# A change to a kernel

A Trainium2 kernel in raw Bass. Each change is traced through the code before it is run; then its result is given, and at the end why.

## The inputs

From the reference program:

~~~python
D_MODEL = 1024
BATCH = 1
SEQ = 256
DEPTH = 2
A_HEADS = 8
A_HEAD_DIM = 64
A_ROT_DIM = A_HEAD_DIM // 4
A_WIDTH = A_HEADS * A_HEAD_DIM
MOBA_BLOCK = 256
MOBA_TOPK = 3
MOBA_Q_CHUNK = 16
B_HEADS = 8
B_NOPE_DIM = 64
B_ROPE_DIM = 32
B_QK_DIM = B_NOPE_DIM + B_ROPE_DIM
B_V_DIM = 64
B_WIDTH = B_HEADS * B_V_DIM
B_Q_RANK = 384
B_KV_RANK = 256
ATTN_Q_BLOCK = 128
ROPE_THETA = 500000.0
N_BRANCH = 2
EPS = 1e-6
NEG = -1e30
D_FF = 2816
N_EXPERTS = 8
EXPERT_TOPK = 2
N_DENSE = (DEPTH + 1) // 2
N_MOE = DEPTH // 2
IN_SPLITS = (A_WIDTH, A_WIDTH, A_WIDTH, B_Q_RANK, B_KV_RANK, B_ROPE_DIM, N_BRANCH * D_MODEL)
IN_WIDTH = sum(IN_SPLITS)
SPLIT_IDX = tuple(int(v) for v in np.cumsum(IN_SPLITS)[:-1])
kernel_name = "hybrid_moba_mla_gated_moe_block"
_drawn_inputs = setup_inputs
def setup_inputs(seed: int = 0) -> dict:
    key = jax.random.key(seed)
    ks = jax.random.split(key, 24)
    f32 = jnp.float32
    def w(k, shape, fan_in):
        return jax.random.normal(k, shape, f32) * (fan_in ** -0.5)
    def g(k, shape):
        return 1.0 + 0.1 * jax.random.normal(k, shape, f32)
    return {
        "x": jax.random.normal(ks[0], (BATCH, SEQ, D_MODEL), f32),
        "attn_norm": g(ks[1], (DEPTH, D_MODEL)),
        "w_in": w(ks[2], (DEPTH, D_MODEL, IN_WIDTH), D_MODEL),
        "moba_q_norm": g(ks[3], (DEPTH, A_HEAD_DIM)),
        "moba_k_norm": g(ks[4], (DEPTH, A_HEAD_DIM)),
        "mla_cq_norm": g(ks[5], (DEPTH, B_Q_RANK)),
        "w_uq": w(ks[6], (DEPTH, B_Q_RANK, B_HEADS * B_QK_DIM), B_Q_RANK),
        "mla_ckv_norm": g(ks[7], (DEPTH, B_KV_RANK)),
        "w_ukv": w(ks[8], (DEPTH, B_KV_RANK, B_HEADS * (B_NOPE_DIM + B_V_DIM)), B_KV_RANK),
        "mla_q_norm": g(ks[9], (DEPTH, B_QK_DIM)),
        "mla_k_norm": g(ks[10], (DEPTH, B_QK_DIM)),
        "w_branch_a": w(ks[11], (DEPTH, A_WIDTH, D_MODEL), A_WIDTH),
        "w_branch_b": w(ks[12], (DEPTH, B_WIDTH, D_MODEL), B_WIDTH),
        "w_out": w(ks[13], (DEPTH, D_MODEL, D_MODEL), D_MODEL),
        "ffn_norm": g(ks[14], (DEPTH, D_MODEL)),
        "dense_w_gate_up": w(ks[15], (N_DENSE, D_MODEL, 2 * D_FF), D_MODEL),
        "dense_w_down": w(ks[16], (N_DENSE, D_FF, D_MODEL), D_FF),
        "router_w": w(ks[17], (N_MOE, D_MODEL, N_EXPERTS), D_MODEL),
        "expert_w_gate_up": w(ks[18], (N_MOE, N_EXPERTS, D_MODEL, 2 * D_FF), D_MODEL),
        "expert_w_down": w(ks[19], (N_MOE, N_EXPERTS, D_FF, D_MODEL), D_FF),
    }
def setup_inputs(seed=0):
    import zlib
    import numpy as np
    out = dict(_drawn_inputs(seed))
    spreads = {}
    factors = {}
    for name, (base, spread) in spreads.items():
        noise = np.random.default_rng([zlib.crc32(name.encode()), seed]).standard_normal(out[name].shape)
        drawn = base * np.exp(spread * noise) if base else spread * noise
        out[name] = __import__('jax').numpy.asarray(drawn.astype(out[name].dtype))
    for name, factor in factors.items():
        out[name] = (out[name] * factor).astype(out[name].dtype)
    return out
~~~

## The kernel

This version passes the check below. Parts that the changes do not touch are left out, as marked.

~~~python
import math
from contextlib import ExitStack
import numpy as np
import concourse.bass as bass
from concourse import mybir
F32 = mybir.dt.float32
F32R = mybir.dt.float32r
I32 = mybir.dt.int32
BF16 = mybir.dt.bfloat16
ALU = mybir.AluOpType
ACT = mybir.ActivationFunctionType
AX_X = mybir.AxisListType.X
P = 128
D = 1024
T = 256
NT = T // P
DT = D // P
# ... lines 18 to 31 left out
NEXP, TOPK = 8, 2
CAP = 96
PASSES = -(-T // CAP)
# ... lines 35 to 46 left out
B_PIECES = {k: slice((0, 4, 6)[k - 2], (4, 6, 8)[k - 2]) if k < 5 else slice(0) for k in range(2, 16)}
STRIPS = 4
STRIP = P // STRIPS
GROUPS = CAP // STRIP
GROUPS_OF = (3, 3, 3, 3, 3, 2, 2, 2)
G_BEFORE = tuple(sum(GROUPS_OF[:i]) for i in range(NEXP + 1))
LATE_LESS = G_BEFORE[NEXP] - GROUPS * NEXP
LEAST = STRIP * min(GROUPS_OF)
SLOT0 = (0, LEAST, T - CAP)
WIDE = [i for i in range(1, NEXP) if GROUPS_OF[i] == GROUPS]
RANK_OF = {i: r for r, i in enumerate(WIDE + [i for i in range(1, NEXP) if i not in WIDE])}
assert GROUPS_OF[0] == GROUPS and LEAST == CAP - STRIP and SLOT0[1] + CAP >= SLOT0[2]
KT_E = D // P
PIECES = 2
PIECE = DFF // STRIPS // PIECES
KT_D = PIECE // STRIP
QUARTER = D // STRIPS
E_UNIT = STRIPS * 2 * PIECE
E_BLOCKS = E_UNIT // QUARTER
DN_UNITS = KT_D * STRIPS // E_BLOCKS
PER_ITEM = PIECES * (KT_E + DN_UNITS)
SLOTS = 12
assert KT_D * STRIP == PIECE and E_BLOCKS * DN_UNITS == KT_D * STRIPS
def gu_no(i, c, b):
# ... lines 71 to 75 left out
def packed_experts(gate_up, down):
    e = gate_up.shape[0]
    g = gate_up.reshape(e, STRIPS, KT_E, STRIP, 2, STRIPS, PIECES, PIECE).transpose(0, 6, 2, 1, 3, 5, 4, 7)
    d = down.reshape(e, STRIPS, PIECES, KT_D, STRIP, STRIPS, QUARTER).transpose(0, 2, 3, 5, 1, 4, 6)
    d = d.reshape(e, PIECES, DN_UNITS, E_BLOCKS, P, QUARTER).transpose(0, 1, 2, 4, 3, 5)
    return np.ascontiguousarray(np.concatenate([g.reshape(e, -1, P, E_UNIT), d.reshape(e, -1, P, E_UNIT)], 1))
def ordinary(i):
    return isinstance(i, int) and i < NEXP
def groups_of(i):
    return GROUPS_OF[i] if ordinary(i) else GROUPS
def groups_before(i):
    return G_BEFORE[i] if ordinary(i) else i * GROUPS + LATE_LESS
def y_place(i, g):
    last = groups_of(i) - 1
    return (7, 0) if g == last else (6, g * QUARTER)
def stage_no(i, c, g):
    if ordinary(i):
        return 2 * G_BEFORE[i] + GROUPS_OF[i] * c + g + 1
    return i * (2 * GROUPS) + (2 * LATE_LESS + GROUPS * c + g + 1)
def stage_ahead(i, c, g):
    if c:
        return stage_no(i, 0, g)
    if ordinary(i):
        return stage_no(i - 1, 1, min(g, GROUPS_OF[i - 1] - 1))
    return i * (2 * GROUPS) + 2 * LATE_LESS
# ... lines 101 to 130 left out
def late_no(i, at, more=0):
# ... lines 132 to 161 left out
        both = lambda a, b: np.concatenate([a, b], 1).reshape(NT, P, rot).transpose(1, 0, 2).reshape(P, NT * rot)
# ... lines 163 to 171 left out
        self.bank, self.fill, self.free, self.done = bank, fill, free, done
# ... lines 173 to 175 left out
    def use(self, bank, evacs=1, fills=1):
# ... lines 177 to 183 left out
def trunk(nc, a, out, h_rows):
# ... lines 185 to 200 left out
        for half in range(2):
# ... lines 202 to 216 left out
                tile["gate", l, k // 4, k % 2] = banks.use(4 + k % 2)
# ... lines 218 to 221 left out
        for half in range(2):
# ... lines 223 to 225 left out
        for t, half in MERGES:
# ... lines 227 to 235 left out
        for half in range(2):
# ... lines 237 to 255 left out
    with ExitStack() as ctx:
        def sb(name, shape, dt=F32):
            return ctx.enter_context(nc.sbuf_tensor(name, shape, dt))
        def sem(name):
            return ctx.enter_context(nc.semaphore(name))
# ... lines 261 to 263 left out
        def over(name, shape, at, dt=F32R):
            return nc.alloc_sbuf_tensor_at(name, shape, dt, offset=at)
        ps = [ctx.enter_context(nc.psum_tensor(f"ps{b}", [P, 512], F32)) for b in range(8)]
        x = sb("x_res", [P, NT, D])
        h = sb("h_scaled", [P, NT, D])
        hT_at, hT_hi = placed("hT_hi", [P, DT, T], F32R)
# ... lines 270 to 279 left out
        MIX_COLS = 20224
        mix_at, mix = placed("mix", [P, MIX_COLS])
# ... lines 282 to 305 left out
        def part(n):
            top[0] += n
            return top[0] - n
# ... lines 309 to 311 left out
        gate = mix[:, o_gate:o_gate + 2 * NT * D].rearrange("p (t c) -> p t c", t=NT)
        sq = [mix[:, o_gate + w * NT * HEADS * B_DIM:o_gate + (w + 1) * NT * HEADS * B_DIM] for w in range(2)]
        o_qka = part(2 * NT * WIDTH)
        qk_a = mix[:, o_qka:o_qka + 2 * NT * WIDTH].rearrange("p (w t c) -> p w t c", w=2, t=NT)
        warm = mix[:, o_qka:o_qka + T].bitcast(BF16)
        o_v = part(2 * NT * WIDTH)
        v = mix[:, o_v:o_v + 2 * NT * WIDTH].rearrange("p (b t c) -> p b t c", b=2, t=NT)
        o_qkb = part(2 * NT * HEADS * B_DIM)
        qk_b = mix[:, o_qkb:o_qkb + 2 * NT * HEADS * B_DIM].rearrange("p (w t c) -> p w t c", w=2, t=NT)
        o_ta = part(4 * 4 * P)
        qkT_a = mix[:, o_ta:o_ta + 4 * 4 * P].rearrange("p (g c) -> p g c", g=4)
        prod = mix[:, o_ta:o_ta + 4 * 512].rearrange("p (t b c) -> p t b c", t=NT, b=2)
        o_tb = part(HEADS * 4 * P)
        qkT_b = mix[:, o_tb:o_tb + HEADS * 4 * P].rearrange("p (g c) -> p g c", g=HEADS)
        assert top[0] <= MIX_COLS, top[0]
        lowT = [over(f"lowT_{n}", [P, 5, T], mix_at + 4 * (o_tb + 5 * T * j)) for j, n in enumerate(("hi", "lo"))]
        yT = [over(f"yT_{n}", [P, DT, T], mix_at + 4 * o_) for n, o_ in (("hi", o_qka), ("lo", o_low))]
        merged = [over(f"merged_{n}", [P, DT, T], mix_at + 4 * (o_tb + DT * T * j)) for j, n in enumerate(("hi", "lo"))]
# ... lines 330 to 333 left out
        pT = mix[:, o_low + 2 * NT * WIDTH:o_low + 2 * NT * WIDTH + 2 * 3 * P].rearrange("p (b c) -> p b c", b=2)
        top[0] = 0
        o = part(NT * 512)
        d_act = mix[:, o:o + NT * 512].rearrange("p (t c) -> p t c", t=NT)
        o = part(NT * 512)
        d_hid = mix[:, o:o + NT * 512].rearrange("p (t c) -> p t c", t=NT)
        d_hidT = [[over(f"d_hidT{b}_{n}", [P, 4, T], mix_at + 4 * part(4 * T)) for n in ("hi", "lo")] for b in range(2)]
        top[0] = 0
        hidT_1_at = part(GROUPS * PIECE)
        o = part(NT * CAP)
        sel = mix[:, o:o + NT * CAP].rearrange("p (t c) -> p t c", t=NT)
        o = part(NT * STRIP)
        meta_w = mix[:, o:o + NT * STRIP].rearrange("p (t c) -> p t c", t=NT)
        o = part(CAP)
        meta_T = mix[:, o:o + CAP]
        o = part(6 * (ITEMS + 2))
# ... lines 350 to 357 stand in the diff
        r128 = [mix[:, o + 128 * j:o + 128 * j + 128].rearrange("p (t e j) -> p t e j", t=NT, e=NEXP) for j in range(2)]
        first_hot = mix[:, o:o + NT * CAP].rearrange("p (t c) -> p t c", t=NT)
        o = part(NEXP * 3)
        counts, ranks, window = (mix[:, o + NEXP * j:o + NEXP * (j + 1)] for j in range(3))
        r49 = [mix[:, o_r128 + 64 * j:o_r128 + 64 * j + 49].rearrange("p (e j) -> p e j", e=NEXP - 1) for j in range(2)]
        o = part(16)
# ... lines 364 to 386 stand in the diff
        first_hi_ready = sem("first_hi_ready")
        first_split = sem("first_split")
        used = sem("used")
        filled = [sem(f"bank{b}_filled") for b in range(8)]
# ... lines 391 to 436 left out
        hid_done = sem("hid_done")
# ... lines 438 to 442 left out
        eT_set = sem("eT_set")
        ffn_col_in = sem("ffn_col_in")
        g_row_in = sem("g_row_in")
        router_set = sem("router_set")
# ... lines 447 to 452 stand in the diff
        meta_now = sem("meta_now")
# ... lines 454 to 460 stand in the diff
        items_known = sem("items_known")
        order_known = sem("order_known")
        first_sel = sem("first_sel")
        warm_set = sem("warm_set")
# ... lines 465 to 467 left out
        def view(b, *shape):
            n = math.prod(shape)
            flat = ps[b][:, 0:n]
            return flat if len(shape) == 1 else flat.rearrange("p (a c) -> p a c", a=shape[0])
# ... lines 472 to 489 left out
        def _(sp):
            def rows(ap):
                return ap.rearrange("(k p) c -> p k c", p=P)
            def beside(ap, piece, g):
                (lo, hi), at = BESIDE[piece], FF_AT[FF - 1] + g * DFF
                return rows(ap[lo * P:hi * P, at:at + FF_W[FF - 1]])
# ... lines 496 to 521 left out
            def load_x(t):
                sp.dma_start(x[:, t, :], a["x"][0, t * P:(t + 1) * P, :]).then_inc(x_in[t], 16)
            def load_constants():
                sp.dma_start(cst[:, P:], a["consts"][:, P:]).then_inc(const_in, 16)
                at = 0
                for w, n in (("moba_q_norm", A_DIM), ("moba_k_norm", A_DIM), ("mla_q_norm", B_DIM), ("mla_k_norm", B_DIM)):
                    sp.dma_start(g_heads[:, :, at:at + n], a[w].partition_broadcast(P)).then_inc(heads_in, 16)
                    at += n
                sp.dma_start(ffn_col[:, :], a["ffn_cols"]).then_inc(ffn_col_in, 16)
                sp.dma_start(router[:, :, :], a["router_w"][0].rearrange("(k p) e -> p k e", p=P)).then_inc(router_in, 16)
            sp.dma_start(cst[:, 0:P], a["consts"][:, 0:P]).then_inc(ident_in, 16)
            load_x(0)
            for u, (kind, x0, x1, _) in enumerate(UNITS):
# ... lines 535 to 539 left out
                if u >= RAW:
                    sp.wait_ge(split, u - RAW + 1)
                if kind == "gu" and x0 == FF - 1:
                    for g in range(2):
                        sp.dma_start(one_of_two(raw[r], x1, g), beside(a["dense_w_gate_up"][0], x1, g)).then_inc(raw_in[r], 16)
                else:
                    k, c, src = source(kind, x0, x1)
                    sp.dma_start(raw[r][:, 0:k * c].rearrange("p (k c) -> p k c", k=k), rows(src)).then_inc(raw_in[r], 16)
            def filled_(*key):
                t_ = tile[key]
                sp.wait_ge(filled[t_.bank], t_.fill)
            def first_free(n):
# ... lines 552 to 557 left out
                elif n in (2, 3):
                    sp.wait_ge(split, NU + n - 3)
                elif n == 4:
                    t_ = tile["mT", DEPTH - 1, 1, 1]
                    sp.wait_ge(drained[t_.bank], t_.done)
                    sp.dma_start(g_row, a["ffn_norm"][DEPTH - 1].partition_broadcast(P)).then_inc(g_row_in, 16)
                elif n == 6:
                    sp.wait_ge(used, used_count[U["wo", DEPTH - 1, 1]])
                elif n == 9:
                    filled_("wo", DEPTH - 1, 1, 1)
            def load(n, e, place):
                if n < SLOTS:
                    first_free(n)
                else:
                    sp.wait_ge(e_used, n + 1 - SLOTS)
                sp.dma_start(units[n % SLOTS][:, :], a["experts"][e, place]).then_inc(unit_in[n % SLOTS], 16)
# ... lines 574 to 583 left out
            sp.wait_ge(order_known, 1)
            for i in range(1, NEXP):
                ahead, expert = expert, sp.value_load(order[0:1, RANK_OF[i]:RANK_OF[i] + 1], min_val=1, max_val=NEXP - 1)
# ... lines 587 to 591 left out
            def load_late(i, e):
                for at in range(PER_ITEM):
                    sp.wait_ge(e_used, late_no(i, at, 1 - SLOTS))
                    sp.dma_start(units[at % SLOTS][:, :], a["experts"][e, at]).then_inc(unit_in[at % SLOTS], 16)
            sp.wait_ge(items_known, 1)
            last = sp.value_load(last_item[0:1, 0:1], min_val=NEXP - 1, max_val=ITEMS - 1)
            with sp.If(last > NEXP - 1):
                for k in range(1, PASSES):
# ... lines 600 to 605 stand in the diff
                pe.wait_ge(drained[t.bank], t.free)
            def start(t):
                if t.free:
                    fill(t)
            def evacuated(t):
# ... lines 611 to 613 left out
            def three(out_, left, u, cols, first, final):
                (l_hi, l_lo), q = left, u % SPLIT
                pe.matmul(out_, l_hi, w_hi[q][:, cols], start=first, stop=False, skip_group_check=True)
                pe.matmul(out_, l_hi, w_lo[q][:, cols], start=False, stop=False, skip_group_check=True)
                return pe.matmul(out_, l_lo, w_hi[q][:, cols], start=False, stop=final, skip_group_check=True)
            def three_w(out_, u, cols, right, first, final):
                (r_hi, r_lo), q = right, u % SPLIT
                pe.matmul(out_, w_hi[q][:, cols], r_hi, start=first, stop=False, skip_group_check=True)
                pe.matmul(out_, w_hi[q][:, cols], r_lo, start=False, stop=False, skip_group_check=True)
                return pe.matmul(out_, w_lo[q][:, cols], r_hi, start=False, stop=final, skip_group_check=True)
# ... lines 624 to 639 left out
            def mixer(l):
# ... lines 641 to 717 left out
                def scores(heads):
# ... lines 719 to 724 left out
                    for k in heads:
                        t_ = tile["s", l, k]
                        q, key = q_k(k)
                        pe.matmul(ps[t_.bank][:, P:3 * P], q[:, P:T], key, start=True, stop=True).then_inc(filled[t_.bank], 1)
# ... lines 729 to 737 left out
                    t_ = tile["gate", l, c, t]
# ... lines 739 to 759 left out
                def values(k):
# ... lines 761 to 780 left out
                    for hd in heads:
                        out_, vv = of(hd)
                        last = pe.matmul(out_[:, P:T], vv[:, 1, :], pT[:, hd % 2, 2 * P:3 * P], start=False, stop=True,
                                         skip_group_check=True)
# ... lines 785 to 959 left out
            def routing():
# ... lines 961 to 990 left out
                pe.matmul(bank[:, 8:16], before, chosen[:, 1, :], start=False, stop=True, skip_group_check=True).then_inc(filled[t_.bank], 1)
                for t in range(NT):
                    cols = slice(8 * t, 8 * t + 8)
# ... lines 994 to 998 left out
            def strip(q):
                return slice(STRIP * q, STRIP * (q + 1))
# ... lines 1001 to 1008 left out
            def down_unit(i, c, u, arriving):
                if isinstance(i, int):
# ... lines 1011 to 1018 left out
            def places(no):
                pe.wait_ge(sel_ready, no)
                for t in range(NT):
                    for q in range(STRIPS):
                        last = pe.matmul(ps[7][strip(q), QUARTER:QUARTER + CAP], meta_w[:, t, :], sel[:, t, :],
                                         start=t == 0, stop=t == NT - 1, skip_group_check=True)
                last.then_inc(meta_done, 1)
            def gather_first():
# ... lines 1027 to 1029 left out
                for b in range(KT_E):
                    for t in range(NT):
                        for q in range(STRIPS):
                            at = QUARTER * q + STRIP * b
                            last = pe.matmul(ps[4 + b // 2][strip(q), (b % 2) * CAP:(b % 2 + 1) * CAP], x[:, t, at:at + STRIP],
                                             first_hot[:, t, :], start=t == 0, stop=t == NT - 1, skip_group_check=True)
                    if b % 2:
                        last.then_inc(first_rows, 1)
            def gate_up_e(i, c):
                first = isinstance(i, int) and i + c == 0
                for b in range(KT_E):
                    unit = gate_up_unit(i, c, b)
                    if first and b % 2 == 0:
                        pe.wait_ge((first_act, first_dve)[b // 2 % 2], b // 4 + 1)
                    for g in range(groups_of(i)):
                        if first:
                            if b == 0 and g == 2:
                                pe.wait_ge(first_dve, 1)
                        elif b == 0:
                            pe.wait_ge(hid_done, stage_ahead(i, c, g))
                            if c == 0:
                                pe.wait_ge(eT_set, groups_before(i) + (g + 1 - GROUPS))
                        for gu in range(2):
                            for q in range(STRIPS):
                                at = (2 * q + gu) * PIECE
                                last = pe.matmul(ps[2 * g + gu][strip(q), 0:PIECE], eT[:, g, STRIP * b:STRIP * (b + 1)],
                                                 unit[:, at:at + PIECE], start=b == 0, stop=b == KT_E - 1, skip_group_check=True)
                        if b == KT_E - 1 and g < groups_of(i) - 1:
                            last.then_inc(gu_done, 1)
                    last.then_inc(e_used, 1)
                    if c == 1 and b == 1 and isinstance(i, int) and i < NEXP - 1:
                        if i == 0:
                            pe.wait_ge(meta_next, 1)
# ... lines 1063 to 1068 stand in the diff
                bank, at = y_place(i, g)
                last = pe.matmul(ps[bank][strip(s), at:at + QUARTER], hidT[c][:, g, STRIP * k:STRIP * (k + 1)],
                                 unit[:, blk * QUARTER:(blk + 1) * QUARTER], start=c + k + at == 0,
                                 stop=c == 1 and k == KT_D - 1, skip_group_check=True)
                if g == groups_of(i) - 1 and blk == E_BLOCKS - 1:
                    last.then_inc(e_used, 1)
                return last
            def down_e(i, c):
                n = groups_of(i)
                for k in range(KT_D):
                    for g in range(n):
                        if k == 0:
# ... lines 1081 to 1088 stand in the diff
                            last.then_inc(y_done, 1)
            def down_last(i, c):
                n = groups_of(i)
                whole = STRIPS * KT_D // E_BLOCKS * E_BLOCKS - E_BLOCKS
                apart = whole // STRIPS
                for k in range(apart):
                    for g in range(n):
                        if k == 0:
                            pe.wait_ge(hidT_set, stage_no(i, c, g))
                        for s in range(STRIPS):
                            down_block(i, c, k, g, s, g == 0)
                for g in range(n):
                    for k in range(apart, KT_D):
                        for s in range(STRIPS):
# ... lines 1103 to 1125 left out
            for i in range(NEXP):
                gate_up_e(i, 0)
                if i:
                    down_e(i - 1, 1)
                else:
                    places(1)
# ... lines 1132 to 1147 stand in the diff
                act.wait_ge(filled[t_.bank], t_.fill)
            act.dma_start(gcol_first, a["attn_norm"].rearrange("l (r c) -> (l r) c", c=P)).then_inc(first_gain_in, 16)
            for name, w, n in (("ffn", "ffn_norm", DT), ("cq", "mla_cq_norm", 3), ("ckv", "mla_ckv_norm", 2)):
                r = DEPTH * G0[name] - FIRST_GAINS
                act.dma_start(gcol_rest[r:r + DEPTH * n, :], a[w].rearrange("l (r c) -> (l r) c", c=P)).then_inc(gain_in, 16)
            act.wait_ge(half_set, 1)
            act.activation(ss_h[:, 0, :], half_neg[:, :], ACT.Square)
            def copy_out(dst, t_, src):
                act.copy(dst, src).then_inc(drained[t_.bank], 1)
            def scaled_out(dst, t_, src, t):
                act.mul(dst, src, rs_x[:, t:t + 1]).then_inc(drained[t_.bank], 1)
            def hi(u):
# ... lines 1160 to 1162 left out
                act.copy(w_hi[u % SPLIT][:, 0:SIZE[u]], raw[u % RAW][:, 0:SIZE[u]]).then_inc(hi_ready, 1)
# ... lines 1164 to 1178 left out
            def low_out(l, t):
                act.wait_ge(norm_rstd, 4 * l + t + 1)
                for name, j, n, at in (("cq", 0, Q_RANK, 0), ("ckv", 1, KV_RANK, Q_RANK)):
# ... lines 1182 to 1184 left out
                    act.activation(mix[:, o_gate + c * Q_RANK:o_gate + c * Q_RANK + n], ps[t_.bank][:, 0:n], ACT.Square,
# ... lines 1186 to 1188 left out
            def mixer(l):
# ... lines 1190 to 1208 left out
                for j, rs in enumerate(((0, 1), (2,), (3, 4))):
                    t_ = tile["lowT", l, j]
                    full(t_)
                    for n, r in enumerate(rs):
                        g = gain(l, "cq", r) if r < 3 else gain(l, "ckv", r - 3)
                        act.mul(lowT[0][:, r, :], ps[t_.bank][:, n * T:(n + 1) * T], g).then_inc(lowT_hi_set, 1)
# ... lines 1215 to 1279 left out
                    t_ = tile["gate", l, c, t]
# ... lines 1281 to 1312 left out
                        t_ = tile["gate", l, c, t]
# ... lines 1314 to 1321 left out
                for n, (t, half) in enumerate(MERGES):
# ... lines 1323 to 1326 left out
                    act.copy(merged[0][:, 4 * half:4 * half + 4, t * P:(t + 1) * P], view(t_.bank, 4, P)).then_inc(merged_hi_set, 1)
# ... lines 1328 to 1333 left out
            def turned_y(l, quad):
# ... lines 1335 to 1337 left out
                act.copy(yT[0][:, 4 * b + 2 * j:4 * b + 2 * j + 2, :], view(t_.bank, 2, T)).then_inc(yT_hi_set, 1)
            def dense():
# ... lines 1340 to 1346 left out
                def turned_high(j):
                    for t in range(NT):
                        act.wait_ge(d_turn, 2 * j + t + 1)
                        act.copy(d_hidT[j % 2][0][:, 0:BLOCKS[j], t * P:(t + 1) * P],
                                 view((4 if j == 0 else 2) + t, BLOCKS[j], P)).then_inc(d_turned_hi, 1)
# ... lines 1352 to 1368 left out
            act.copy(w_hi[0][:, 0:LOW], raw[0][:, 0:LOW]).then_inc(first_hi_ready, 1)
            act.copy(w_hi[0][:, LOW:2 * LOW], raw[0][:, LOW:2 * LOW]).then_inc(hi_ready, 1)
# ... lines 1371 to 1402 left out
            def gathered_first():
                act.wait_ge(ffn_col_in, 16)
                for n, bank in enumerate((4, 6)):
                    act.wait_ge(first_rows, 2 * n + 1)
                    for m in range(2):
                        b = 4 * n + m
                        last = act.mul(eT[:, :, STRIP * b:STRIP * (b + 1)],
                                       ps[bank][:, m * CAP:(m + 1) * CAP].rearrange("p (g c) -> p g c", g=GROUPS), ffn_col[:, b:b + 1])
                    last.then_inc(first_act, 1)
            def silu_e(i, c):
                n = groups_of(i) - 1
                ahead = 2 * (G_BEFORE[i] - i) if ordinary(i) else i * (2 * GROUPS - 2) + 2 * LATE_LESS
                for g in range(groups_of(i)):
                    if g < n:
                        act.wait_ge(gu_done, ahead + (n * c + g + 1))
                    elif isinstance(i, int):
# ... lines 1419 to 1421 left out
                    if not (isinstance(i, int) and i + c == 0):
                        act.wait_ge(hidT_set, stage_ahead(i, c, g))
                    act.activation(e_act[:, g, :], ps[2 * g][:, 0:PIECE], ACT.Silu).then_inc(e_silu, 1)
            def results(i):
                act.wait_ge(meta_now, i + 1)
                n = groups_of(i)
                for g in range(n):
                    if g < n - 1:
                        act.wait_ge(y_done, i + 1)
                    elif isinstance(i, int):
# ... lines 1432 to 1434 left out
                    bank, at = y_place(i, g)
                    act.mul(y_rows[:, g, :], ps[bank][:, at:at + QUARTER], gate_now[:, g:g + 1]).then_inc(y_out, 1)
            gathered_first()
            act.wait_ge(route_ready, 1)
# ... lines 1439 to 1445 stand in the diff
                    results(i - 1)
                else:
                    act.wait_ge(h_out, 16 * NT)
                silu_e(i, 1)
            results(NEXP - 1)
            act.wait_ge(items_known, 1)
            last = act.value_load(last_item[0:1, 0:1], min_val=NEXP - 1, max_val=ITEMS - 1)
            with act.If(last > NEXP - 1):
                with act.Fori(NEXP, ITEMS) as i:
# ... lines 1455 to 1462 stand in the diff
            def step(ins):
                steps[0] += 1
                ins.then_inc(dve_step, 1)
                dve.wait_ge(dve_step, steps[0])
# ... lines 1467 to 1473 left out
            def hT_low(n, t, halves=range(2)):
                for g in halves:
                    t_ = tile["hT", n, t, g]
                    dve.wait_ge(hT_hi_set, 16 * n + 8 * t + 4 * g + 4)
                    for m in range(4):
                        kt = 4 * g + m
                        cols = slice(t * P, (t + 1) * P)
                        dve.scalar_tensor_tensor(
                            out=hT_lo[:, kt, cols], in0=ps[t_.bank][:, m * P:(m + 1) * P], scalar=gain(*NORM_GAIN[n], kt),
                            in1=hT_hi[:, kt, cols].bitcast(F32), op0=ALU.mult, op1=ALU.subtract).then_inc(drained[t_.bank], 1)
            def head_pieces(l, w):
# ... lines 1485 to 1512 left out
                def total():
                    step(dve.tensor_tensor(x12, x12, tmp, ALU.add))
                    dve.sem_inc(qk_normed, 1)
                return [scale] * (w % 2) + [gains] * (w != 2) + [cross, straight, total]
            def mixer(l):
# ... lines 1518 to 1541 left out
                def softmax_max(k):
# ... lines 1543 to 1546 left out
                    ins = dve.tensor_tensor(sc[:, k % 2, :], ps[t_.bank][:, 0:3 * P], con("mask"), ALU.add)
# ... lines 1548 to 1635 left out
                def times_gate(t, half, b):
                    t_ = tile["br", l, half, t, b]
                    full(t_)
                    cols = slice(b * D + half * 512, b * D + (half + 1) * 512)
                    dve.tensor_tensor(prod[:, t, b, :], ps[t_.bank][:, :], gate[:, t, cols], ALU.mult).then_inc(drained[t_.bank], 1)
                def merge(t, half):
# ... lines 1642 to 1647 left out
                    dve.tensor_tensor(prod[:, t, 0, :], prod[:, t, 0, :], prod[:, t, 1, :], ALU.add).then_inc(merged_sum, 1)
                def merged_low(t, half):
# ... lines 1650 to 1652 left out
                    dve.tensor_tensor(parts[1], view(t_.bank, 4, P), parts[0].bitcast(F32), ALU.subtract).then_inc(drained[t_.bank], 1)
# ... lines 1654 to 1665 left out
            def add_to_x(t, *key, halves=range(2)):
                for half in halves:
# ... lines 1668 to 1672 left out
                    xs = x[:, t, half * 512:(half + 1) * 512]
                    dve.tensor_tensor(xs, xs, ps[t_.bank][:, :], ALU.add).then_inc(drained[t_.bank], 1)
            def dense():
# ... lines 1676 to 1682 left out
                def turned_low(j):
                    for t in range(NT):
                        dve.wait_ge(d_turned_hi, 2 * j + t + 1)
                        cols = slice(t * P, (t + 1) * P)
# ... lines 1687 to 1701 left out
            def turned_x(t):
                t_ = tile["xT", t, 1]
                full(t_)
                dve.tensor_copy(xT[:, 4:8, t * P:(t + 1) * P], view(t_.bank, 4, P)).then_inc(drained[t_.bank], 1)
# ... lines 1706 to 1709 left out
            dve.memset(mix[:, o_qka:o_qka + T], 1.0).then_inc(warm_set, 1)
# ... lines 1711 to 1751 left out
                dve.tensor_copy(route[:, 2 + 2 * t, 0:ITEMS + 1], con("token")[:, t:t + 1].broadcast_to([P, ITEMS + 1]))
# ... lines 1753 to 1755 left out
            raw_lg = view(t_.bank, NT, NEXP)
            lower = con("lower8").rearrange("p (e j) -> p e j", e=NEXP).unsqueeze(1).broadcast_to([P, NT, NEXP, NEXP])
            step(dve.tensor_copy(lg, raw_lg))
# ... lines 1759 to 1761 left out
            step(dve.tensor_tensor(r128[1], other, own, ALU.is_equal))
            step(dve.tensor_tensor(r128[1], r128[1], lower, ALU.mult))
            step(dve.tensor_tensor(r128[0], r128[0], r128[1], ALU.add))
            step(dve.reduce_sum(tmp16, r128[0], AX_X))
            dve.tensor_scalar(chosen_b, tmp16, TOPK - 0.5, None, ALU.is_lt).then_inc(sel_bits, 1)
            step(dve.tensor_scalar(chosen, tmp16, TOPK - 0.5, None, ALU.is_lt))
            sign, others = tmp16, less
            dve.tensor_scalar(sign, chosen, 2.0, -1.0, ALU.mult, ALU.add)
            step(dve.tensor_scalar(others, chosen, -1.0, 1.0, ALU.mult, ALU.add))
            r_ = tile["rank"]
            full(r_)
            dve.tensor_tensor(sign, sign, view(r_.bank, NT, NEXP), ALU.mult).then_inc(drained[r_.bank], 1)
            n_ = tile["total"]
            full(n_)
            step(dve.tensor_tensor(others, others, view(n_.bank, NT, NEXP), ALU.mult))
            dve.wait_ge(drained[r_.bank], r_.done)
            step(dve.tensor_tensor(route[:, 0:2, 1:1 + NEXP], sign, others, ALU.add))
            dve.wait_ge(norm_rstd, 8)
            for t in range(NT):
                last = dve.tensor_scalar(first_hot[:, t, :], con("slot_no"), route[:, t, 1:2], rs_x[:, t:t + 1], ALU.is_equal, ALU.mult)
# ... lines 1782 to 1785 left out
            step(dve.reduce_max(r2[0], lg, AX_X))
            dve.tensor_tensor(lg, lg, r2[0].unsqueeze(2).broadcast_to([P, NT, NEXP]), ALU.subtract).then_inc(route_ready, 1)
            dve.wait_ge(drained[n_.bank], n_.done)
            slot_no = con("slot_no")
# ... lines 1790 to 1812 stand in the diff
                for t in range(NT):
                    dve.tensor_scalar(sel[:, t, :], slot_no, stage[:, t:t + 1], None, ALU.is_equal)
                both = stage[:, 2:6].rearrange("p (t m) -> p t m", t=NT).unsqueeze(2).broadcast_to([P, NT, STRIP // 2, 2])
                dve.tensor_copy(meta_w.rearrange("p t (k m) -> p t k m", m=2), both).then_inc(sel_ready, 1)
            def gathered(i):
                dve.wait_ge(e_used, gu_no(i - 1, 1, KT_E - 1) + 1 if isinstance(i, int) else late_no(i, 0))
                dve.wait_ge(rows_in, 16 * (G_BEFORE[i + 1] - GROUPS) if ordinary(i) else i * (16 * GROUPS) + 16 * LATE_LESS)
                for g in range(groups_of(i)):
                    dve.transpose(eT[:, g, :], x_rows[:, g, :]).then_inc(eT_set, 1)
            def gathered_first():
                dve.wait_ge(ffn_col_in, 16)
                for n, bank in enumerate((5, 7)):
                    dve.wait_ge(first_rows, 2 * n + 2)
                    for m in range(2):
                        b = 4 * n + 2 + m
                        last = dve.tensor_scalar(eT[:, :, STRIP * b:STRIP * (b + 1)],
                                                 ps[bank][:, m * CAP:(m + 1) * CAP].rearrange("p (g c) -> p g c", g=GROUPS),
                                                 ffn_col[:, b:b + 1], None, ALU.mult)
                    last.then_inc(first_dve, 1)
            def hidden_e(i, c):
                for g in range(groups_of(i)):
                    n = stage_no(i, c, g)
                    dve.wait_ge(e_silu, n)
                    dve.tensor_tensor(e_act[:, g, :], e_act[:, g, :], ps[2 * g + 1][:, 0:PIECE], ALU.mult).then_inc(hid_done, 1)
                    dve.wait_ge(hid_done, n)
                    dve.transpose(hidT[c][:, g, :], e_act[:, g, :]).then_inc(hidT_set, 1)
            def one_hot_next(i):
                expert = dve.value_load(order[0:1, RANK_OF[i]:RANK_OF[i] + 1], min_val=1, max_val=NEXP - 1)
                one_hot(expert + 1, i + 1)
            def item(i):
                if 0 < i < NEXP - 1:
# ... lines 1844 to 1850 stand in the diff
                    one_hot_next(1)
# ... lines 1852 to 1857 stand in the diff
            dve.wait_ge(route_exp, 1)
            step(dve.tensor_tensor(ex, ex, chosen, ALU.mult))
            step(dve.reduce_sum(r2[1], ex, AX_X))
            step(dve.reciprocal(r2[2], r2[1]))
            step(dve.tensor_tensor(ex, ex, r2[2].unsqueeze(2).broadcast_to([P, NT, NEXP]), ALU.mult))
            def gates_of(k):
# ... lines 1864 to 1867 left out
            def slots_of(k):
                at = 1 + k * NEXP
                return dve.scalar_tensor_tensor(out=route[:, 0:2, at:at + NEXP], in0=sign, scalar=float(-SLOT0[k]), in1=others,
                                                op0=ALU.add, op1=ALU.add)
            step(gates_of(0))
# ... lines 1873 to 1880 left out
            step(dve.tensor_tensor(same, other, own, ALU.is_equal))
            step(dve.tensor_tensor(same, same, below, ALU.mult))
            step(dve.tensor_tensor(more, more, same, ALU.add))
            rank = ranks[:, 1:]
            step(dve.reduce_sum(rank, more, AX_X))
            dve.memset(window[:, 0:1], float(STRIP))
            dve.tensor_scalar(window[:, 1:], rank, len(WIDE) - 0.5, float(STRIP), ALU.is_lt, ALU.mult)
            step(dve.tensor_tensor(more, rank.unsqueeze(1).broadcast_to([P, n, n]),
                                   slot_no[:, 0:n].unsqueeze(2).broadcast_to([P, n, n]), ALU.is_equal))
            step(dve.tensor_tensor(more, more, slot_no[:, 1:NEXP].unsqueeze(1).broadcast_to([P, n, n]), ALU.mult))
            step(dve.reduce_sum(rank, more, AX_X))
            dve.tensor_copy(order[0:1, :], rank[0:1, :]).then_inc(order_known, 1)
            step(dve.tensor_scalar(window, window, 0.5, None, ALU.subtract))
            step(dve.tensor_tensor(counts, counts, window, ALU.subtract))
            step(dve.reduce_max(r2[3][:, 0:1], counts, AX_X))
            step(dve.tensor_scalar(r2[4][:, 0:1], r2[3][:, 0:1], float(LEAST + 1), float(ITEMS - NEXP), ALU.is_gt, ALU.mult))
            step(dve.tensor_scalar(r2[5][:, 0:1], r2[4][:, 0:1], float(NEXP - 1), None, ALU.add))
            dve.tensor_copy(last_item[0:1, 0:1], r2[5][0:1, 0:1]).then_inc(items_known, 1)
            slots_of(2)
            gates_of(2)
            at = 1 + NEXP
            step(slots_of(1))
            step(dve.tensor_tensor(chosen, route[:, 0:2, at:at + NEXP], window.unsqueeze(1).broadcast_to([P, NT, NEXP]), ALU.is_gt))
# ... lines 1904 to 1922 stand in the diff
            pool.wait_ge(half_set, 1)
            def rstd(dst, src, parts, ms_sem, n, done, times=1):
                for lo, hi, width in parts:
                    last = pool.tensor_scalar(dst[:, lo:hi], src[:, lo:hi], times / width, times * EPS, ALU.mult, ALU.add)
# ... lines 1927 to 1930 left out
            def norm_rs(n):
                for t in range(NT):
                    pool.wait_ge(norm_sq, 2 * n + t + 1)
                    pool.tensor_scalar(rs_x[:, t:t + 1], ms_x[:, t:t + 1], 1.0, EPS, ALU.mult, ALU.add).then_inc(norm_ms, 1)
# ... lines 1935 to 1975 left out
            def fetch(i):
                pool.wait_ge(meta_next, i + 1)
                if i > 1:
                    pool.wait_ge(eT_set, groups_before(i) - GROUPS)
# ... lines 1980 to 2005 stand in the diff
def build(nc, shapes):
    args = {n: nc.dram_tensor(f"in_{n}_dram", s, F32, kind="ExternalInput").ap() for n, s in shapes.items()}
    out = nc.dram_tensor("out_dram", (1, T, D), F32, kind="ExternalOutput").ap()
    h_rows = nc.dram_tensor("h_rows_dram", (T, D), F32, kind="Internal").ap()
    trunk(nc, args, out, h_rows)
def kernel(**inputs):
# ... lines 2012 to 2017 left out
    arrays["ffn_cols"] = np.ascontiguousarray(
        np.asarray(inputs["ffn_norm"])[DEPTH - 1].reshape(STRIPS, KT_E, STRIP).transpose(0, 2, 1).reshape(P, KT_E))
# ... lines 2020 to 2022 left out
~~~

## The check

Each version is built for the chip and then run in the instruction-level simulator with its race detector on. The run must end, and the outputs must be finite and agree with the reference within bounds. A version can fail by a data race, a semaphore race, a deadlock, NaN or inf, wrong values, a read of memory that it has not written, or a refusal by the build. The simulator fills memory that was never written with NaN and refuses most reads of bytes that still belong to an earlier tile.

## Change 1, to the kernel above

~~~diff
--- before.py
+++ after.py
@@ -350,8 +350,10 @@
         route = mix[:, o:o + 6 * (ITEMS + 2)].rearrange("p (q i) -> p q i", q=6)
         o = part(6)
         stage = mix[:, o:o + 6]
-        o = part(3 * GROUPS)
-        gate_next, gate_kept, gate_now = (mix[:, o + GROUPS * j:o + GROUPS * (j + 1)] for j in range(3))
+        o = part(5 * GROUPS)
+        gate_next, gate_kept, gate_now, token_next, token_kept = (mix[:, o + GROUPS * j:o + GROUPS * (j + 1)] for j in range(5))
+        o = part(T)
+        token_no = mix[:, o:o + T]
         o = part(16 * 5)
         r16 = [mix[:, o + 16 * j:o + 16 * j + 16].rearrange("p (t e) -> p t e", t=NT) for j in range(5)]
         o = o_r128 = part(2 * 128)
@@ -364,23 +366,22 @@
         r2 = [mix[:, o + 2 * j:o + 2 * j + 2] for j in range(8)]
         ints = -(-(mix_at + 4 * top[0]) // 32) * 32
         last_item = over("last_item", [1, 1], ints, I32)
-        rows_next, rows_kept, rows_now = (over(n, [P, GROUPS], ints + 32 * (j + 1), I32)
-                                          for j, n in enumerate(("rows_next", "rows_kept", "rows_now")))
-        order = over("order", [1, NEXP - 1], ints + 128, I32)
+        rows_next = over("rows_next", [P, GROUPS], ints + 32, I32)
+        order = over("order", [1, NEXP - 1], ints + 64, I32)
         o_units = o_ta - 4 * E_UNIT
-        assert ints + 160 <= mix_at + 4 * o_units
+        assert ints + 96 <= mix_at + 4 * o_units
         g_row = mix[:, o_ta:o_ta + D]
         in_mix = [over(f"m_unit{n}", [P, E_UNIT], mix_at + 4 * (o_units + E_UNIT * n), F32) for n in range(4)]
         in_split = [over(f"s_unit{n}", [P, E_UNIT], e_at + 4 * E_UNIT * n, F32) for n in range(8)]
         units = [in_mix[3], in_mix[2], in_split[0], in_split[1], in_mix[1], in_mix[0]] + in_split[2:]
         xT = over("xT", [P, DT, T], hT_at, F32)
         e_act = over("e_act", [P, GROUPS, PIECE], hT_at, F32)
+        spread = over("spread", [P, GROUPS, T], hT_at + 4 * GROUPS * PIECE, F32)
         eT = over("eT", [P, GROUPS, D // STRIPS], hT_at + 4 * DT * T, F32)
         hidT = [over("hidT_0", [P, GROUPS, PIECE], hT_at + 4 * (DT * T + GROUPS * D // STRIPS), F32),
                 over("hidT_1", [P, GROUPS, PIECE], mix_at + 4 * hidT_1_at, F32)]
         x_rows, y_rows = (h[:, t, 0:GROUPS * QUARTER].rearrange("p (g c) -> p g c", g=GROUPS) for t in range(NT))
         h_quarters = h_rows.rearrange("t (r c) -> (t r) c", r=STRIPS)
-        out_quarters = out[0].rearrange("t (r c) -> (t r) c", r=STRIPS)
         raw_in = [sem(f"raw{r}_in") for r in range(RAW)]
         hi_ready = sem("hi_ready")
         split = sem("split")
@@ -447,6 +448,8 @@
         h_gained = sem("h_gained")
         h_out = sem("h_out")
         x_out = sem("x_out")
+        spread_set = sem("spread_set")
+        spread_done = sem("spread_done")
         meta_done = sem("meta_done")
         meta_turned = sem("meta_turned")
         meta_next = sem("meta_next")
@@ -454,7 +457,6 @@
         rows_in = sem("rows_in")
         y_out = sem("y_out")
         rows_added = sem("rows_added")
-        rows_landed = sem("rows_landed")
         route_exp = sem("route_exp")
         sel_bits = sem("sel_bits")
         route_ready = sem("route_ready")
@@ -600,6 +602,10 @@
                     load_late(k * NEXP, 0)
                     with sp.Fori(1, NEXP) as e:
                         load_late(e + k * NEXP, e)
+            for t in range(NT):
+                sp.wait_ge(rows_added, last * NT + (t + 1))
+                sp.dma_start(out[0, t * P:(t + 1) * P, :], x[:, t, :]).then_inc(x_out, 16)
+            sp.wait_ge(x_out, 16 * NT)
         @block.tensor
         def _(pe):
             def fill(t):
@@ -1063,6 +1069,32 @@
                         else:
                             pe.wait_ge(y_out, groups_before(i))
                         places(i + 2)
+                    if c == 1 and b in (3, 5) and ordinary(i) and i:
+                        if b == 3:
+                            pe.wait_ge(meta_turned, min(i + 2, NEXP))
+                        spread_rows(i - 1, (b - 3) // 2)
+            def spread_block(i, t, g, base):
+                for s in range(STRIPS):
+                    bank, at = base + s // 2, s % 2 * QUARTER
+                    last = pe.matmul(ps[bank][:, at:at + QUARTER], spread[strip(s), g, t * P:(t + 1) * P], y_rows[strip(s), g, :],
+                                     start=g + at == 0, stop=g == groups_of(i) - 1, skip_group_check=True)
+                return last
+            def spread_rows(i, t):
+                pe.wait_ge(y_out, groups_before(i) + groups_of(i))
+                pe.wait_ge(spread_set, i + 1)
+                if not ordinary(i) or t:
+                    pe.wait_ge(rows_added, i * NT + t)
+                for g in range(groups_of(i)):
+                    last = spread_block(i, t, g, 6)
+                last.then_inc(spread_done, 1)
+            def spread_last(i):
+                pe.wait_ge(spread_set, i + 1)
+                for g in range(groups_of(i)):
+                    pe.wait_ge(y_out, groups_before(i) + g + 1)
+                    for t in range(NT):
+                        last = spread_block(i, t, g, 2 * t)
+                        if g == groups_of(i) - 1:
+                            last.then_inc(spread_done, 1)
             def down_block(i, c, k, g, s, arriving):
                 u, blk = divmod(STRIPS * k + s, E_BLOCKS)
                 unit = down_unit(i, c, u, arriving and blk == 0)
@@ -1081,8 +1113,8 @@
                             pe.wait_ge(hidT_set, stage_no(i, c, g))
                         if k == 0 and g == 0 and c == 0:
                             pe.wait_ge(meta_turned, min(i + 2, NEXP) if isinstance(i, int) else i + 1)
-                            if isinstance(i, int) and i:
-                                pe.wait_ge(y_out, groups_before(i))
+                            if ordinary(i) and i:
+                                pe.wait_ge(rows_added, i * NT)
                         for s in range(STRIPS):
                             last = down_block(i, c, k, g, s, g == 0)
                         if c == 1 and k == KT_D - 1 and g == n - 2:
@@ -1132,16 +1164,19 @@
                 gate_up_e(i, 1)
                 down_e(i, 0)
             down_last(NEXP - 1, 1)
+            spread_last(NEXP - 1)
             pe.wait_ge(items_known, 1)
             last = pe.value_load(last_item[0:1, 0:1], min_val=NEXP - 1, max_val=ITEMS - 1)
             with pe.If(last > NEXP - 1):
                 with pe.Fori(NEXP, ITEMS) as i:
-                    pe.wait_ge(y_out, groups_before(i))
+                    pe.wait_ge(rows_added, i * NT)
                     places(i + 1)
                     for c in range(PIECES):
                         gate_up_e(i, c)
                     for c in range(PIECES):
                         down_e(i, c)
+                    for t in range(NT):
+                        spread_rows(i, t)
         @block.scalar
         def _(act):
             def full(t_):
@@ -1439,7 +1474,6 @@
             act.activation(r16[4], r16[0], ACT.Exp).then_inc(route_exp, 1)
             act.activation(ss_h[:, 0, :], r16[0].rearrange("p t e -> p (t e)"), ACT.Silu)
             keep_rows(1)
-            act.dma_start(out[0].rearrange("(t p) c -> p t c", p=P), x[:, :, :]).then_inc(x_out, 16)
             for i in range(NEXP):
                 silu_e(i, 0)
                 if i:
@@ -1455,8 +1489,6 @@
                     for c in range(PIECES):
                         silu_e(i, c)
                     results(i)
-            act.wait_ge(rows_added, last * (16 * GROUPS) + 16 * (GROUPS + LATE_LESS))
-            act.copy(r2[0], r2[1])
         @block.vector
         def _(dve):
             steps = [0]
@@ -1790,23 +1822,33 @@
             def stage_item(staged_, column, n_staged):
                 dve.tensor_copy(staged_, route[:, :, bass.ds(column, 1)].rearrange("p q i -> p (q i)")).then_inc(staged, 1)
                 dve.wait_ge(staged, n_staged)
-            def places_now(i, rows, gate):
-                dve.wait_ge(rows_landed, i + 1)
+            def places_now(i, token, gate):
                 dve.wait_ge(meta_next, i + 1)
-                dve.tensor_copy(rows_now[:, :], rows[:, :])
                 dve.tensor_copy(gate_now, gate).then_inc(meta_now, 1)
+                for g in range(groups_of(i)):
+                    last = dve.tensor_scalar(spread[:, g, :], token_no, token[:, g:g + 1], None, ALU.is_equal)
+                last.then_inc(spread_set, 1)
             def keep_places(i):
                 dve.wait_ge(meta_next, i + 1)
                 if i:
                     dve.wait_ge(meta_now, i)
-                dve.tensor_copy(rows_kept[:, :], rows_next[:, :])
+                    dve.wait_ge(spread_set, i)
+                dve.tensor_copy(token_kept, token_next)
                 dve.tensor_copy(gate_kept, gate_next)
+            def add_rows(i, base=(6, 6)):
+                for t in range(NT):
+                    dve.wait_ge(spread_done, i * NT + (t + 1))
+                    for half in range(2):
+                        xs = x[:, t, half * 512:(half + 1) * 512]
+                        last = dve.tensor_tensor(xs, xs, ps[base[t] + half][:, :], ALU.add)
+                    last.then_inc(rows_added, 1)
             def places_next(i):
                 dve.wait_ge(meta_done, i + 1)
                 dve.transpose(meta_T, ps[7][:, QUARTER:QUARTER + CAP]).then_inc(meta_turned, 1)
                 dve.wait_ge(meta_turned, i + 1)
                 by_group = meta_T.rearrange("p (g i) -> p g i", g=GROUPS)
                 dve.tensor_scalar(rows_next[:, :], by_group[:, :, 0], float(STRIPS), con("strip_no"), ALU.mult, ALU.add)
+                dve.tensor_copy(token_next, by_group[:, :, 0])
                 dve.tensor_copy(gate_next, by_group[:, :, 1]).then_inc(meta_next, 1)
             def one_hot(column, n_staged):
                 stage_item(stage, column, n_staged)
@@ -1844,7 +1886,7 @@
                     one_hot_next(i + 1)
                 hidden_e(i, 0)
                 if i:
-                    places_now(i - 1, rows_kept, gate_kept)
+                    places_now(i - 1, token_kept, gate_kept)
                 else:
                     places_next(0)
                     dve.wait_ge(order_known, 1)
@@ -1852,6 +1894,9 @@
                 if i < NEXP - 1:
                     keep_places(i)
                     places_next(i + 1)
+                if i:
+                    add_rows(i - 1)
+                if i < NEXP - 1:
                     gathered(i + 1)
                 hidden_e(i, 1)
             gathered_first()
@@ -1904,19 +1949,25 @@
             for t in range(NT):
                 last = dve.tensor_tensor(route[:, 3 + 2 * t, at:at + NEXP], chosen[:, t, :], ex[:, t, :], ALU.mult)
             step(last)
+            for n, w in ((0, CAP), (CAP, CAP), (2 * CAP, T - 2 * CAP)):
+                last = dve.tensor_scalar(token_no[:, n:n + w], slot_no[:, 0:w], float(n), None, ALU.add)
+            step(last)
             for i in range(NEXP):
                 item(i)
-            places_now(NEXP - 1, rows_next, gate_next)
+            places_now(NEXP - 1, token_next, gate_next)
+            add_rows(NEXP - 1, (0, 2))
             last = dve.value_load(last_item[0:1, 0:1], min_val=NEXP - 1, max_val=ITEMS - 1)
             with dve.If(last > NEXP - 1):
                 with dve.Fori(NEXP, ITEMS) as i:
                     one_hot(i + 1, i + 1)
                     dve.wait_ge(meta_now, i)
+                    dve.wait_ge(spread_set, i)
                     places_next(i)
                     gathered(i)
-                    places_now(i, rows_next, gate_next)
+                    places_now(i, token_next, gate_next)
                     for c in range(PIECES):
                         hidden_e(i, c)
+                    add_rows(i)
         @block.gpsimd
         def _(pool):
             pool.memset(half_neg[:, :], -0.5).then_inc(half_set, 1)
@@ -1980,26 +2031,14 @@
                 for g in range(groups_of(i)):
                     pool.indirect_dma_start(x_rows[:, g, :], None, h_quarters,
                                             bass.IndirectOffsetOnAxis(rows_next[:, g:g + 1], 0)).then_inc(rows_in, 16)
-            def add_rows(i):
-                if i:
-                    pool.wait_ge(rows_added, 16 * groups_before(i))
-                pool.sem_inc(rows_landed, 1)
-                for g in range(groups_of(i)):
-                    pool.wait_ge(y_out, groups_before(i) + g + 1)
-                    pool.indirect_dma_start(out_quarters, bass.IndirectOffsetOnAxis(rows_now[:, g:g + 1], 0), y_rows[:, g, :], None,
-                                            compute_op=ALU.add).then_inc(rows_added, 16)
             pool.wait_ge(h_out, 16 * NT)
-            pool.wait_ge(x_out, 16)
             for i in range(1, NEXP):
                 fetch(i)
-                add_rows(i - 1)
-            add_rows(NEXP - 1)
             pool.wait_ge(items_known, 1)
             last = pool.value_load(last_item[0:1, 0:1], min_val=NEXP - 1, max_val=ITEMS - 1)
             with pool.If(last > NEXP - 1):
                 for i in range(NEXP, ITEMS):
                     fetch(i)
-                    add_rows(i)
 _INS = ["x", "attn_norm", "w_in", "moba_q_norm", "moba_k_norm", "mla_cq_norm", "w_uq", "mla_ckv_norm", "w_ukv",
         "mla_q_norm", "mla_k_norm", "w_branch_a", "w_branch_b", "w_out", "ffn_norm", "dense_w_gate_up",
         "dense_w_down", "router_w"]
~~~

### Trace

1. Hunks in order.
- Layout: adds `token_next`, `token_kept` (3 columns each) and `token_no` (256 columns) in `mix`.
- Drops `rows_kept`, `rows_now`, `out_quarters`; `order` moves to `ints + 64`; adds `spread` [128, 3, 256] over `hT_at`.
- Semaphores: adds `spread_set`, `spread_done`; drops `rows_landed`.
- SP: stores `x` to `out` at the end, after `rows_added`.
- PE: adds `spread_block` and `spread_rows` (banks 6, 7), called in `gate_up_e` at c = 1, b = 3 and 5, and `spread_last` (banks 0 to 3 for item 7), called after `down_last`.
- PE `down_e`: the `y_out` wait becomes `rows_added >= i * NT`; the same in the late loop, which gains `spread_rows`.
- ACT: the early store of `x` and the final wait go.
- DVE: `places_now` builds `spread`; `keep_places` copies tokens; `add_rows` adds PSUM into `x`; `token_no` is filled.
- Pool: the scatter-add `add_rows` goes, with its waits on `x_out`, `rows_added`, `y_out`.

2. Space. DFF = 2816 gives PIECE = 2816 / 4 / 2 = 352, QUARTER = 256, KT_D = 11, KT_E = 8. `spread` starts at 4·3·352 = 4224 bytes and has 3072 bytes, so it ends at 7296. `eT` starts at 4·8·256 = 8192, and `e_act` ends at 4224, so nothing overlaps. `mix` grows by 262 columns and the integer area shrinks by 64 bytes. `ITEMS` and some of the parts ahead of `o_ta` are left out, so the assert on `o_units` cannot be summed.

3. First writes. `token_no` is written in pieces 96, 96, 64 and closed by `step(last)`. `token_next` is written in `places_next`, ahead of the `gate_next` copy that carries `meta_next`. `keep_places` and `places_now` wait for `meta_next >= i + 1`. `spread` is written whole per group in `places_now`, and PE reads it after `pe.wait_ge(spread_set, i + 1)`. `token_kept` is written without an increment, but `places_next(i + 1)` follows with a wait for `meta_turned >= i + 2`, raised by a later DVE instruction, before `places_now` reads it.

4. Is `spread` overwritten while PE reads it? `places_now(i - 1)` runs in `item(i)`. `item(i - 1)` ran `add_rows(i - 2)`, which waits for `spread_done >= (i - 2)·2 + 2`, the last read of the previous `spread`. For item 7, `places_now(7)` follows `add_rows(6)` and its wait for `spread_done >= 14`. That wait closes it.

5. Counts and cycles. For i = 1, `spread_rows(0, 0)` needs `y_out >= 3`, `spread_set >= 1`, `meta_turned >= 3`. DVE in `item(1)` gives `spread_set` 1 in `places_now(0)`, then `places_next(2)` needs `meta_done >= 3`, given by `places(3)` at b = 1, before b = 3. `add_rows(0)` waits for `spread_done` 1, adds, and raises `rows_added` to 1; `spread_rows(0, 1)` waits for 0·2 + 1 = 1. `down_e(1, 0)` waits for 2. For i = 4 the values are `spread_done` 7, 8 and `rows_added` 7, 8, with `down_e(4, 0)` waiting for 8. For i = 7, `meta_turned >= min(9, 8) = 8` is met since `item(6)`. `spread_last(7)` raises `spread_done` to 15, 16; SP waits for 7·2 + 1 = 15 and 16. No cycle appears.

6. Reuse of banks 6 and 7 across engines. `spread_rows(i, 0)` has no `rows_added` wait for ordinary items, but `down_e(i, 0)` earlier on PE waited for `i * NT`. ACT's reads in `results` are covered by the `y_out` wait, DVE's transpose of `ps[7]` by `meta_turned`. `places(i + 2)` follows `down_e(i - 1, 0)`, so the earlier adds are done. `spread_last` writes banks 0 to 3 after `down_last`, which waited on `hidT_set`. `y_rows` is rewritten by `results(i)` after `y_done`, raised by a matmul later than the spread matmuls; the Trainium skill page "PSUM — Partial Sum Buffer" states that matmuls start and complete in program order.

7. Which PE tile does each matmul of `spread_block` use? The stationary operand is `spread[strip(s), g, t * P:(t + 1) * P]` and the moving one `y_rows[strip(s), g, :]`. Both start at partition 32·s with K = 32, M = 128, N = 256. The Trainium skill page "TensorE: Matmul & The Clock Gate" says the row of the tile position is the operands' start partition, and that small-K matmuls in distinct row groups run concurrently, starting about 4 ns apart. So s = 0, 1, 2, 3 are four different row tiles. The printed matmuls of `gate_up_e`, `down_block` and `places` differ: they take all 128 partitions as K and slice the output by `strip`, which is column tiling.

8. Where do those row tiles write? With `bank, at = base + s // 2, s % 2 * QUARTER` and base 6: s = 0 goes to bank 6, columns 0:256; s = 1 to bank 6, columns 256:512; s = 2 to bank 7, 0:256; s = 3 to bank 7, 256:512. Every output spans all 128 partitions, so all four quadrants. Does anything separate s = 0 from s = 1? The loop `for s in range(STRIPS)` issues them back to back; only the last matmul of the last group carries `then_inc(spread_done, 1)`, and no wait stands inside `spread_block`. The Trainium skill page "PSUM — Partial Sum Buffer" says that different row tiles cannot access one bank at the same time, that software must synchronise them, and that two such writes into one bank and quadrant raise the collision error, measured from 4 fp32 columns on. Program order of completion does not keep them apart, since they overlap in flight. Disjoint columns do not help. The pair s = 0, s = 1 in bank 6 is therefore a PSUM bank conflict, first at `spread_rows(0, 0)` during `gate_up_e(1, 1)` at b = 3, on every schedule.

9. Flags and values. `start=g + at == 0` is set for g = 0 at s = 0 and s = 2, clearing each bank's bits on four quadrants; s = 1 and s = 3 then overwrite clear columns, and later groups accumulate. Output column 256·s + c lands in `x[:, t, half * 512:...]` with half = s // 2, matching QUARTER layout. Empty slots carry token 0 and gate 0 if the matmul in `places` gives zeros there, adding zero rows. Apart from step 8 the sums are right.

10. Final store. SP reads `x[:, t, :]` after `rows_added >= 15 + t`, carried by the second add of that tile, and then waits for `x_out >= 32`. The earlier readers of `x` in `gather_first` finished before `first_dve`. ACT's store of `h` is left out.

11. Weighing. Counts, first writes and cross-engine bank reuse close. The one fault on the printed lines is step 8: two row tiles writing bank 6 (and then bank 7) with no wait between them, met at the first spread of item 0 on every run. The Trainium skill does not say whether the build catches this first. The space assert of step 2 is unsummed. The forecast is a PSUM bank conflict, reported as a data race.

Verdict before the run: it fails with a data race (chance of passing: 25 in 100).

### Result

The version failed with a data race.

~~~text
PsumBankConflict: PSUM bank conflict (core 0): PE WRITE(ps6) and the earlier PE WRITE(ps6) both use PSUM bank 6, partitions 0-31, and nothing orders them: the earlier instruction is PE instruction #3737 and engine PE is only synchronized with PE instructions through #3688. PSUM collision: two Tensor Engine matmuls from different row tiles (stationary operands at SBUF partitions 0 and 32, tiling mode 32x128) write the same PSUM bank quadrant (partitions 0-127 and 0-127) without ordering. The PE array runs different row tiles of one tiling mode concurrently; on trn2 this is NRT error 1004 (PSUM_COLLISION) at 4 or more fp32 columns per matmul and silently wrong sums at 1-2 columns.
Prior Instruction I-6244 :  PE Matmult wait:S[spread_set]>=1 out=[dt.float32@ps6_set:[[512, 128], [1, 256]]] in=[dt.float32@h_scaled_set+1024:[[2048, 32], [1, 256]], dt.float32@spread_76_set:[[768, 32], [1, 128]]] start_tensor_calc=True stop_tensor_calc=False tile_size=(32, 128) tile_position=(0, 0) 
Current Instruction I-6245 :  PE Matmult out=[dt.float32@ps6_set+256:[[512, 128], [1, 256]]] in=[dt.float32@h_scaled_set+66560:[[2048, 32], [1, 256]], dt.float32@spread_76_set+24576:[[768, 32], [1, 128]]] start_tensor_calc=False stop_tensor_calc=False tile_size=(32, 128) tile_position=(32, 0) 
~~~

## Trying a fix

Step 8 found it: I-6244 (s = 0, row 0) and I-6245 (s = 1, row 32) both write ps6, unordered. Banks 0 to 5 hold gate-up sums, so the even strips finish first and a PE wait precedes the odd ones; `spread_last` shares the fault.

~~~diff
--- before.py
+++ after.py
@@ -451,4 +451,5 @@
         spread_set = sem("spread_set")
         spread_done = sem("spread_done")
+        spread_half = sem("spread_half")
         meta_done = sem("meta_done")
         meta_turned = sem("meta_turned")
@@ -1074,6 +1075,6 @@
                             pe.wait_ge(meta_turned, min(i + 2, NEXP))
                         spread_rows(i - 1, (b - 3) // 2)
-            def spread_block(i, t, g, base):
-                for s in range(STRIPS):
+            def spread_block(i, t, g, base, odd):
+                for s in range(odd, STRIPS, 2):
                     bank, at = base + s // 2, s % 2 * QUARTER
                     last = pe.matmul(ps[bank][:, at:at + QUARTER], spread[strip(s), g, t * P:(t + 1) * P], y_rows[strip(s), g, :],
@@ -1085,15 +1086,21 @@
                 if not ordinary(i) or t:
                     pe.wait_ge(rows_added, i * NT + t)
-                for g in range(groups_of(i)):
-                    last = spread_block(i, t, g, 6)
-                last.then_inc(spread_done, 1)
+                for odd in range(2):
+                    if odd:
+                        pe.wait_ge(spread_half, i * NT + (t + 1))
+                    for g in range(groups_of(i)):
+                        last = spread_block(i, t, g, 6, odd)
+                    last.then_inc((spread_half, spread_done)[odd], 1)
             def spread_last(i):
                 pe.wait_ge(spread_set, i + 1)
-                for g in range(groups_of(i)):
-                    pe.wait_ge(y_out, groups_before(i) + g + 1)
-                    for t in range(NT):
-                        last = spread_block(i, t, g, 2 * t)
-                        if g == groups_of(i) - 1:
-                            last.then_inc(spread_done, 1)
+                for odd in range(2):
+                    if odd:
+                        pe.wait_ge(spread_half, i * NT + NT)
+                    for g in range(groups_of(i)):
+                        pe.wait_ge(y_out, groups_before(i) + g + 1)
+                        for t in range(NT):
+                            last = spread_block(i, t, g, 2 * t, odd)
+                            if g == groups_of(i) - 1:
+                                last.then_inc((spread_half, spread_done)[odd], 1)
             def down_block(i, c, k, g, s, arriving):
                 u, blk = divmod(STRIPS * k + s, E_BLOCKS)
~~~

Each phase now has one row tile per bank, and the wait on `spread_half` covers every matmul of the even phase. The even phase's start clears the bank's bits, so odd strips still overwrite columns 256:512. `spread_half` rises twice per item, reaching i * NT + t + 1, and 16 after item 7; only PE waits on it. The remaining risk is a later fault that the first one hid, likely in left-out lines or the space assert, which the build already passed. Chance of passing: 82 in 100.

The patched version passed the check.

The pass bears out the ordering of the row tiles in banks 6 and 7; no run tested the `spread_last` hunk alone, and the patched version was not run on a chip. The patch cures the fault. It gives up the overlap of even strips with odd ones, while the two strips of one phase write different banks and may still overlap; in `spread_last` odd strips wait for every result of item 7. "Banks 0 to 5 hold gate-up sums" is true only for three-group items: items 5 to 7 use banks 0 to 3.

## Why change 1 failed

Different row tiles of one tiling mode run concurrently, so they must not write one bank quadrant unordered, even at disjoint columns. The rule is in the message and on the PSUM page that step 8 cites. Before the change the printed expert matmuls took all 128 partitions as K, and a DMA did the adding.

A chip would be harmed: at 256 fp32 columns, page and message both give error 1004 (not run on a chip).

The trace in hindsight. Step 8 decided it, building on step 7. One clause of step 2 is false as written: `spread` (bytes 4224 to 7296) is clear of `e_act` and `eT`, but it lies inside `xT` and `hT_hi`, which take bytes 0 to 8192 from `hT_at`, as `e_act` already does; neither run reported this overlap. The first result settles two doubts from step 11: the build did not refuse the pair, and the assert on `o_units` left unsummed in step 2 held. Step 6 rested partly on left-out lines (the end of `down_last`, the last group's wait in `results`). Step 9 rested on a stated condition about empty slots. The failing run stopped too early to test that condition or the counts of step 5 beyond the first spread; the patched version kept those counts and passed. Neither result shows whether the late loop was entered.

To carry over. When a change adds matmuls whose operands are sliced to fewer than 128 partitions and start at different ones, so that they use different row tiles (here K = 32), list the PSUM bank and quadrants that each row tile writes. Two row tiles of one tiling mode that write one bank quadrant need separate banks, separate quadrants, or a wait or an explicit drain between them, even when their columns are disjoint.
